# A change to a kernel

A Trainium2 kernel in Tile. Each change is traced through the code before it is run; then its result is given, and at the end why.

## The inputs

From the reference program:

~~~python
D_MODEL = 1024
BATCH = 1
SEQ = 1024
DEPTH = 1
DEC_BATCH = 8
DEC_SEQ = 4
PAST_LEN = 2048
PAGE_SIZE = 128
DN_HEADS = 4
DN_DK = 128
DN_DV = 128
CONV_W = 4
DN_CHUNK = 64
DN_QK = DN_HEADS * DN_DK
DN_V = DN_HEADS * DN_DV
CONV_DIM = 2 * DN_QK + DN_V
SW_GROUPS = ((128, 1), (512, 4), (2048, 16))
SW_HEADS = 4
SW_DH = 64
SW_W = SW_HEADS * SW_DH
SW_BLOCK = 128
IN_SIZES = (DN_QK, DN_QK, DN_V, DN_HEADS, DN_HEADS, DN_V) + (SW_W,) * (3 * len(SW_GROUPS))
IN_DIM = sum(IN_SIZES)
MIX_OUT = DN_V + SW_W
MEM_LEN = 256
MEM_HEADS = 4
MEM_DH = D_MODEL // MEM_HEADS
PEER_HEADS = 8
PEER_NKEYS = 128
PEER_N = PEER_NKEYS * PEER_NKEYS
PEER_DQ = 256
PEER_DHALF = PEER_DQ // 2
PEER_TOPK = 16
PEER_BLOCK = 128
NORM_EPS = 1e-6
kernel_name = 'hymba_deltanet_dilated_peer_step'
F32 = jnp.float32
~~~

The reference program's inputs, by name, type and shape:

~~~text
x_prompt: float32 [1, 1024, 1024]
x_sample: float32 [8, 4, 1024]
state_delta: float32 [1, 8, 4, 128, 128]
state_conv: float32 [1, 8, 3, 1536]
cache_win1: float32 [1, 8, 128, 2, 4, 64]
cache_win2: float32 [1, 8, 512, 2, 4, 64]
cache_win3: float32 [1, 8, 2048, 2, 4, 64]
cache_mem_kv: float32 [1, 8, 256, 2, 4, 256]
mem_prompt: float32 [1, 256, 1024]
g_mix: float32 [1, 1024]
w_in: float32 [1, 1024, 4360]
conv_w: float32 [1, 4, 1536]
a_log: float32 [1, 4]
dt_bias: float32 [1, 4]
g_onorm: float32 [1, 128]
w_out: float32 [1, 768, 1024]
g_memq: float32 [1, 1024]
g_memkv: float32 [1, 1024]
w_mq: float32 [1, 1024, 1024]
w_mkv: float32 [1, 1024, 2048]
w_mo: float32 [1, 1024, 1024]
g_ffn: float32 [1, 1024]
w_pq: float32 [1, 1024, 2048]
sub_keys: float32 [1, 8, 2, 128, 128]
expert_u: float32 [1, 16384, 1024]
expert_v: float32 [1, 16384, 1024]
g_final: float32 [1024]
~~~

## The kernel

This version passes the check below. Parts that the changes do not touch are left out, as marked.

~~~python
from contextlib import ExitStack
from itertools import chain
import numpy as np
import concourse.bacc as bacc
import concourse.bass as bass
import concourse.tile as tile
from concourse import bass_utils, mybir
from concourse._compat import with_exitstack
F32 = mybir.dt.float32
F32R = mybir.dt.float32r
BF16 = mybir.dt.bfloat16
I32 = mybir.dt.int32
U32 = mybir.dt.uint32
AF = mybir.ActivationFunctionType
ALU = mybir.AluOpType
AX = mybir.AxisListType
PSUM = bass.MemoryType.PSUM
DRAM = bass.MemoryType.DRAM
P = 128
D = 1024
KD = 8
NE = 16384
UT = 32
GI = 4
STEPS = (1, 5)
PACE = (1, 2, 2, 2, 2, 2, 2, 2, 2)
RATES = (3100, 3100, 2300, 2300)
EARLY = 28
NDT = 8
NTM = 5
SEQ = 1024
NS = 32
NB = 8
TD = 4
GROUPS = ((0, 256), (256, 512), (768, 256))
SG = 0
DG = 1
ND = GROUPS[DG][1]
COPIES = 4
WB = 3
NTK = 6
GAT = 4
EPS = 1e-6
DH = 64
NEG = -1.0e30
DILS = (1, 4, 16)
WBS = (128, 512, 2048)
LEVELS = (1, 2, 4, 8, 16, 32, 64)
CF_PARTS = (("ident", 128), ("tri", 128), ("mean", 1), ("triS", 32),
            ("sameS", 32), ("ones", 1), ("eps", 2), ("indb", 8))
CB_PARTS = (("bm", 256), ("iota16", 16), ("iota", 128), ("wm", 896), ("wmS", 480), ("lvl", 896), ("capT", 128), ("capN", 128), ("capTS", 32), ("capNS", 32), ("hh", 128))
def _offsets(parts):
    out, o = {}, 0
    for n, w in parts:
        out[n] = (o, w)
        o += w
    return out, o
CF_OFF, CF_N = _offsets(CF_PARTS)
CB_OFF, CB_N = _offsets(CB_PARTS)
def const_arrays():
    f = np.zeros((P, CF_N), np.float32)
    b = np.zeros((P, CB_N), np.float32)
    def cf(n):
        o, w = CF_OFF[n]
        return f[:, o:o + w]
    def cb(n):
        o, w = CB_OFF[n]
        return b[:, o:o + w]
    i = np.arange(P)
    cf("ident")[:] = np.eye(P)
    cf("tri")[:] = i[:, None] <= i[None, :]
    cb("capT")[:] = np.where(i[:, None] <= i[None, :], 0.0, NEG)
# ... lines 73 to 108 left out
class Kern:
    def __init__(self, ctx, tc, I, O):
        self.tc, self.nc, self.I, self.O = tc, tc.nc, I, O
        self.const = ctx.enter_context(tc.tile_pool(name="const", bufs=1))
        self.sb = ctx.enter_context(tc.tile_pool(name="sb", bufs=1))
        self.ps = ctx.enter_context(tc.tile_pool(name="ps", bufs=1, space=PSUM))
        self.dr = ctx.enter_context(tc.tile_pool(name="dr", bufs=1, space=DRAM))
# ... lines 116 to 119 left out
        self.gate = iter(())
        self.busy, self.calls = False, 0
        self.zq = []
    def mm(self, out, lhsT, rhs, **kw):
        x = self.nc.tensor.matmul(out, lhsT, rhs, **kw)
        n = int(np.prod(out.shape[1:]))
        self.work += max(n, 64) * (4 if rhs.dtype == F32 else 1)
        if self.work > self.rate:
            self.work -= self.rate
            traced = self.nc.cur_bb.bb.instructions
            x = next((traced[i] for i in range(len(traced) - 1, -1, -1) if traced[i].engine == mybir.EngineType.DVE))
            self.anchors.append(x)
    def paced(self, steps):
        it = iter(self.anchors)
        while True:
            x = next(it, None)
            with self.tc.issue_after(x) if x is not None else ExitStack():
                if next(steps, self) is self:
                    return
    def t(self, shape, tag, bufs, dt=F32):
        self.uid += 1
        return self.sb.tile(list(shape), dt, tag=tag, name=f"{tag}_{self.uid}", bufs=bufs)
    def p(self, shape, tag="ps", dt=F32):
        self.uid += 1
        bufs = {"ps": 2, "tp": 2, "po": 1, "dl": 3}[tag]
        return self.ps.tile(list(shape), dt, tag=tag, name=f"{tag}_{self.uid}", bufs=bufs)
    def tmp(self, shape=(P, 4, P), dt=F32):
        if int(np.prod(shape[1:])) <= P:
            return self.t(shape, "tms", 4, dt)
        return self.t(shape, "tmp", NTM, dt)
    def dtmp(self, shape=(P, 4, P), dt=F32):
        return self.t(shape, "dtm", NDT, dt)
    def small(self, shape, dt=F32):
        return self.t(shape, "small", 6, dt)
    def dsm(self, shape, dt=F32):
        return self.t(shape, "dsm", 11, dt)
    def sel(self, shape, dt=F32):
        return self.t(shape, "sel", 8, dt)
    def setup(self):
        nc, I = self.nc, self.I
        self.x0 = self.t((P, KD, GROUPS[0][1] + NS), "O", 1)
        self.load_x(0, self.x0)
        cf = self.const.tile([P, CF_N], F32, name="cf")
        nc.sync.dma_start(cf, I["cf"])
        self.C = {n: cf[:, o:o + w] for n, (o, w) in CF_OFF.items()}
        cb = self.const.tile([P, CB_N], BF16, name="cb")
        nc.gpsimd.dma_start(cb, I["cb"])
        self.CB = {n: cb[:, o:o + w] for n, (o, w) in CB_OFF.items()}
        identb = self.const.tile([P, P], BF16, name="identb")
        nc.vector.tensor_copy(identb, self.C["ident"])
        self.identb = identb
        gains = self.const.tile([P, 5, KD], F32, name="gains")
        nc.sync.dma_start(gains, I["gains"])
        self.gains = gains
        gon = self.const.tile([P, P], F32, name="gon")
        nc.sync.dma_start(gon, I["g_onorm"].to_broadcast([P, P]))
        self.gon = gon
        al = self.const.tile([P, 2, 4], F32, name="al")
        nc.sync.dma_start(al[:, 0], I["a_log"].to_broadcast([P, 4]))
        nc.sync.dma_start(al[:, 1], I["dt_bias"].to_broadcast([P, 4]))
        na = self.const.tile([P, 4], F32, name="na")
        nc.scalar.activation(na, al[:, 0], AF.Exp)
        nc.vector.tensor_scalar(na, na, -1.0, None, op0=ALU.mult)
        self.nega, self.dtb = na, al[:, 1]
        cw = self.const.tile([P, 12, 4], F32, name="cw")
        nc.sync.dma_start(cw, I["conv_w"])
        self.cw = cw
        hist = self.const.tile([P, 12, 3], F32, name="hist")
        nc.vector.memset(hist, 0.0)
        self.hist = hist
        S = self.const.tile([P, 4, P], F32, name="Sst")
        nc.vector.memset(S, 0.0)
        self.S = S
        self.hk = self.dr.tile([P, 2, P], F32, name="hk")
        self.hv = self.dr.tile([P, 256], F32, name="hv")
        self.kscr = [None] + [self.dr.tile([P, 2, SEQ], F32, name=f"kscr{g}") for g in (1, 2)]
        self.vscr = [None] + [self.dr.tile([2, P, 4, 256], F32, name=f"vscr{g}") for g in (1, 2)]
        self.hscr = self.dr.tile([SEQ + NS, D], F32, name="hscr")
        self.fscr = self.dr.tile([SEQ + NS, D], F32, name="fscr")
        self.gscr = self.dr.tile([ND // UT, P, P * UT], F32, name="gscr")
        self.tscr = self.dr.tile([2, P, KD, ND], F32, name="tscr")
        self.uscr = self.dr.tile([EARLY, P, ND], F32, name="uscr")
        self.mscr = self.dr.tile([2, P, 2048], F32, name="mscr")
# ... lines 203 to 228 left out
    def operand(self, a, n, kn=KD, tags=(("fr", 1, 3), ("acc", 1, 3), ("oh", 1, 2))):
        if self.gi:
            return ([a[:, k] for k in range(kn)],)
        hi, lo, k = [], self.t((P, kn, n), "A", 1, F32R), 0
        for tag, bufs, m in tags:
            m = min(m, kn - k)
            if m:
                x = self.t((P, m, n), tag, bufs, F32R)
                self.split(a[:, k:k + m, :n], x, lo[:, k:k + m, :n])
                hi += [x[:, j] for j in range(m)]
                k += m
        return hi, [lo[:, k] for k in range(kn)]
    @staticmethod
    def products(x, y):
        pairs = [(x[0], y[0])] if len(x) == 1 else [(x[0], y[0]), (x[0], y[1]), (x[1], y[0])]
        return [(u[k], v[k]) for u, v in pairs for k in range(len(u))]
    def contract(self, q, terms):
        for j, (x, y) in enumerate(terms):
            self.mm(q, x, y, start=j == 0, stop=j == len(terms) - 1)
    def sprinkle(self, k):
        if self.busy:
            return
        self.busy = True
        self.calls += 1
        for _ in range(k if k > 100 else STEPS[self.calls > 9]):
            next(self.gate, None)
        self.busy = False
    def norm_T(self, src, g, n, dst):
        nc, C = self.nc, self.C
        nb = -(-n // P)
# ... lines 259 to 280 left out
    def proj_T(self, w, a, n, m=P):
        q = self.p((P, n))
        self.contract(q[:m], [(x[:, :m], y[:, :n]) for x, y in self.products(w, a)])
        return q[:m]
    def mem_kv(self, a):
        nc, I, O = self.nc, self.I, self.O
        nc.sync.dma_start(a, I["memT"].rearrange("(k p) m -> p k m", p=P))
        self.norm_T(a, 2, 256, a)
        yield
        for i in range(4):
            for j in (i, 4 + i):
                ws = []
                for kh in range(2):
                    w = self.t((P, 4, 256), "zz", 2)
                    nc.sync.dma_start(w, I["w_mkv"][j][:, 4 * kh:4 * kh + 4])
                    ws.append(w)
                dst = self.tmp((P, 2, 256))
                for c in range(2):
                    cs = slice(c * P, (c + 1) * P)
                    q = self.p((P, 256))
                    for k in range(KD):
                        w = ws[k // 4][:, k % 4]
                        if j < 4:
                            self.mm(q, w[:, cs], a[:, k, :256], start=k == 0, stop=k == KD - 1)
                        else:
                            self.mm(q, a[:, k, cs], w, start=k == 0, stop=k == KD - 1)
                    nc.scalar.activation(dst[:, c], q, AF.Copy)
                if j < 4:
                    nc.sync.dma_start(O["p_memk"][:, 2 * i:2 * i + 2], dst)
                else:
                    nc.sync.dma_start(O["p_memv"].rearrange("(m p) c -> p m c", p=P)[:, :, i * 256:(i + 1) * 256], dst)
                nc.sync.dma_start(self.mscr[j // 4, :, i * 512:(i + 1) * 512], dst.rearrange("p a b -> p (a b)"))
            yield
    def load_x(self, gi, h):
        nc, I = self.nc, self.I
        t0, L = GROUPS[gi]
        nc.sync.dma_start(h[:, :, :L], I["xpT"].rearrange("(k p) t -> p k t", p=P)[:, :, t0:t0 + L])
        if gi == SG:
            nc.sync.dma_start(h[:, :, L:L + NS], I["xsT"].rearrange("(k p) t -> p k t", p=P))
    def gates(self, gi, L, n, a):
        nc, I = self.nc, self.I
        gb = self.t((P, 4, 2, 4), "gb", 1)
        w = self.t((P, KD, 8), "wab", 1)
        nc.sync.dma_start(w, I["w_ab"])
        ab = self.tmp((8, n))
        raw = [([x[:, k] for k in range(KD)],) for x in (w, a)]
        nc.scalar.activation(ab, self.proj_T(raw[0], raw[1], n, m=8), AF.Copy)
        nb = L // P
        q = self.p((P, 4, 8))
        x = self.small((P, 4, 8))
        if gi == SG:
            nc.vector.memset(x, 0.0)
        for b in range(nb):
            nc.tensor.transpose(q[:, b], ab[:, b * P:(b + 1) * P], self.C["ident"][:8, :8])
        nc.vector.tensor_copy(x[:, :nb], q[:, :nb])
        if gi == SG:
            nc.tensor.transpose(q[:NS, nb], ab[:, L:], self.C["ident"][:8, :8])
            nc.vector.tensor_copy(x[:NS, nb], q[:NS, nb])
            nb += 1
        x = x[:, :nb]
        nc.scalar.activation(gb[:, :nb, 1], x[:, :, 4:8], AF.Sigmoid)
        y = self.small((P, 4, 4))
        y = y[:, :nb]
        nc.vector.tensor_tensor(y, x[:, :, 0:4], self.dtb[:, None, :].to_broadcast([P, nb, 4]), op=ALU.add)
        e = self.small((P, 4, 4))
        e = e[:, :nb]
        nc.vector.tensor_scalar(e, y, -1.0, None, op0=ALU.mult)
        nc.vector.tensor_tensor(e, e, y, op=ALU.max)
        nc.scalar.activation(e, e, AF.Exp, scale=-1.0)
        nc.scalar.activation(e, e, AF.Ln, bias=1.0)
        nc.vector.scalar_tensor_tensor(e, y, 0.0, e, op0=ALU.max, op1=ALU.add)
        nc.vector.tensor_tensor(gb[:, :nb, 0], e, self.nega[:, None, :].to_broadcast([P, nb, 4]), op=ALU.mult)
        return gb
    def conv(self, gi, L, n, ch, q, y, stc, ncv):
        nc, cw = self.nc, self.cw
        pc = self.tmp((P, 3 + L + (56 if stc is not None else 0)))
        nc.gpsimd.tensor_copy(pc[:, 0:3], self.hist[:, ch])
        nc.scalar.activation(pc[:, 3:3 + L], q[:, :L], AF.Copy)
        nc.gpsimd.tensor_copy(self.hist[:, ch], pc[:, L:L + 3])
        acc = self.tmp((P, n))
        views = [(acc[:, :L], lambda j: pc[:, j:j + L])]
        if gi == SG:
            ps = pc[:, 3 + L:3 + L + 56].rearrange("p (b j) -> p b j", b=NB)
            nc.scalar.activation(ps[:, :, 3:7], q[:, L:].rearrange("p (b j) -> p b j", b=NB), AF.Copy)
            nc.gpsimd.tensor_copy(ps[:, :, 0:3], stc[:, ch])
            nc.gpsimd.tensor_copy(ncv[:, ch], ps[:, :, 4:7])
            views.append((acc[:, L:].rearrange("p (b j) -> p b j", b=NB), lambda j: ps[:, :, j:j + TD]))
        for av, xv in views:
            nc.scalar.activation(av, xv(0), AF.Copy, scale=cw[:, ch, 0:1])
            for j in range(1, 4):
                nc.vector.scalar_tensor_tensor(av, xv(j), cw[:, ch, j:j + 1], av, op0=ALU.mult, op1=ALU.add)
        nc.scalar.activation(y, acc, AF.Silu)
    def delta_in(self, gi, L, n, h, a, stc, ncv, qk_all, vz_all, vzs, ssp):
        nc, C = self.nc, self.C
        nb = L // P
        smp = gi == SG
        w, w2 = self.wtile("w_in", 2 * h), self.wtile("w_in", 2 * h + 1)
        qk = qk_all[:, :, h, :n]
        vz = vz_all[:, :, h]
        for c in range(2):
            self.conv(gi, L, n, 4 * c + h, self.proj_T(w[c], a, n), qk[:, c], stc, ncv)
        if gi == 0:
            zT = self.tmp((P, n))
            nc.scalar.activation(zT, self.proj_T(w2[1], a, n), AF.Copy)
        vT = self.tmp((P, n))
        self.conv(gi, L, n, 8 + h, self.proj_T(w2[0], a, n), vT, stc, ncv)
        zp = self.p((P, 4, P))
        if gi == 0:
            for b in range(nb + smp):
                m = P if b < nb else NS
                nc.tensor.transpose(zp[:m, b], zT[:, b * P:b * P + m], C["ident"])
        for b in range(nb if gi else 0):
            self.contract(zp[:, b], [(x[:, b * P:(b + 1) * P], y) for x, y in self.products(a, w2[1])])
        zt = self.tmp((P, 4, P))
        nc.scalar.activation(zt[:, :nb], zp[:, :nb], AF.Silu)
        nc.vector.tensor_tensor(vz[:, :nb, P:], zt[:, :nb], self.gon[:, None, :].to_broadcast([P, nb, P]), op=ALU.mult)
        if smp:
            nc.scalar.activation(zt[:NS, nb], zp[:NS, nb], AF.Silu)
            nc.vector.tensor_tensor(vzs[:NS, 1, h], zt[:NS, nb], self.gon[:NS], op=ALU.mult)
        vp = self.p((P, 4, P), "dl")
        for b in range(nb + smp):
            m = P if b < nb else NS
            nc.tensor.transpose(vp[:m, b], vT[:, b * P:b * P + m], C["ident"])
        nc.scalar.activation(vz[:, :nb, :P], vp[:, :nb], AF.Copy)
        if smp:
            nc.scalar.activation(vzs[:NS, 0, h], vp[:NS, nb], AF.Copy)
        for c in range(2):
            sq = self.tmp((P, n))
            nc.scalar.activation(sq, qk[:, c], AF.Square)
            for b in range(nb):
                self.mm(ssp[:, c, h, b:b + 1], sq[:, b * P:(b + 1) * P], C["ones"], start=True, stop=True)
            if smp:
                self.mm(ssp[:NS, c, h, nb:nb + 1], sq[:, L:], C["ones"], start=True, stop=True)
    def delta_l2(self, gi, L, n, qk, ssp):
        nc, C = self.nc, self.C
        nb = L // P
        smp = gi == SG
        ss = self.small((P, 2, 4, 4))
        for c, sc, bi in ((0, 128.0, 1), (1, 1.0, 0)):
            nc.scalar.activation(ss[:, c, :, :nb], ssp[:, c, :, :nb], AF.Sqrt, scale=sc, bias=C["eps"][:, bi:bi + 1])
            if smp:
                nc.scalar.activation(ss[:NS, c, :, nb], ssp[:NS, c, :, nb], AF.Sqrt, scale=sc, bias=C["eps"][:NS, bi:bi + 1])
        nc.vector.reciprocal(ss[:, :, :, :nb], ss[:, :, :, :nb])
        if smp:
            nc.vector.reciprocal(ss[:NS, :, :, nb], ss[:NS, :, :, nb])
        for h in range(4):
            for c in (1, 0):
                rb = self.p((P, n))
                for b in range(nb):
                    self.mm(rb[:, b * P:(b + 1) * P], ss[:, c, h, b:b + 1].to_broadcast([P, P]), C["ident"], start=True, stop=True)
                if smp:
                    self.mm(rb[:, L:], ss[:NS, c, h, nb:nb + 1].to_broadcast([NS, P]), C["ident"][:NS, :NS], start=True, stop=True)
                nc.vector.tensor_tensor(qk[:, c, h, :n], qk[:, c, h, :n], rb, op=ALU.mult)
    def delta_core(self, m, kT, qT, g, beta, tri, capT, capN, nlev):
        nc, C = self.nc, self.C
        nb = 4
# ... lines 437 to 457 left out
        G = self.p((P, nb, m), "dl")
        for h in range(nb):
            self.mm(G[:m, h, :], kT[:, h, :], kT[:, h, :], start=True, stop=True)
        L = gN
        for h in range(nb):
            nc.vector.scalar_tensor_tensor(L[:m, h, :], G[:m, h, :], beta[:, h:h + 1], gN[:m, h, :], op0=ALU.mult, op1=ALU.mult)
        A = self.p((P, nb, m), "dl")
# ... lines 465 to 468 left out
        def level(l):
            x = self.dtmp((P, nb, m))
            nc.vector.tensor_tensor(x[:m], L[:m], self.CB["lvl"][:m, None, l * P:l * P + m].to_broadcast([m, nb, m]), op=ALU.mult)
            return x
        def half(x, l, up):
            w = LEVELS[l]
            return x.rearrange("p h (s u j) -> p h s u j", u=2, j=w)[:, :, :, up]
        ident = C["ident"][:m, :m]
# ... lines 477 to 485 left out
        for l in range(1, nlev):
# ... lines 487 to 491 left out
            Y = self.p((P, nb, m), "dl")
# ... lines 493 to 513 left out
    def keys_decayed(self, m, kT, ek):
        nc = self.nc
        kp = self.p((P, 4, P), "dl")
        kd = self.dtmp((P, 4, P))
        for h in range(4):
            nc.tensor.transpose(kp[:m, h, :], kT[:, h, :], self.C["ident"])
        for h in range(4):
            nc.scalar.activation(kd[:m, h], kp[:m, h], AF.Copy, scale=ek[:m, h:h + 1])
        return kd
    def out_norm(self, m, o, zg, dst):
        nc, C = self.nc, self.C
# ... lines 525 to 534 left out
            nc.tensor.transpose(tp[:, h], on[:m, h], C["ident"][:m, :m])
        nc.scalar.activation(dst, tp, AF.Copy)
    def delta_block(self, b, qk, vz, gb, oT):
        nc, C, S = self.nc, self.C, self.S
# ... lines 539 to 542 left out
        dl = self.dsm((P, 4))
# ... lines 544 to 569 left out
        self.out_norm(P, os, vz[:, b, :, P:], oT[:, 0:4, bs])
    def delta_sample(self, L, qk, vzs, gb, oT):
        nc, C, I, O = self.nc, self.C, self.I, self.O
        m = NS
# ... lines 574 to 581 left out
        gi = self.dsm((P, 4, NB))
# ... lines 583 to 585 left out
        dl = self.dsm((P, 4, NB))
# ... lines 587 to 622 left out
        smp = gi == SG
# ... lines 624 to 657 left out
        nb, lq = (L // P, P) if g == 0 else (4, L // 4)
# ... lines 659 to 694 left out
    def win_outputs_p(self, g, kt, vt):
        nc, O = self.nc, self.O
        L = GROUPS[2][1]
# ... lines 698 to 713 left out
    def tokview(ap, g):
        if g == 0:
            return ap
        if g == 1:
            return ap.rearrange("p (i r) -> p r i", r=4)
        return ap.rearrange("p (i s c) -> p s i c", s=4, c=4)
    @staticmethod
    def blkview(ap, g):
        if g == 0:
            return ap
        if g == 1:
            return ap.rearrange("p (r i) -> p r i", r=4)
        return ap.rearrange("p (s i c) -> p s i c", s=4, c=4)
    @staticmethod
    def win_blocks(g, gi, nb):
        if g == 0:
            bs = [[0]] if gi == 0 else []
            o = len(bs)
            return bs + [list(range(b, min(b + 2, nb))) for b in range(o, nb, 2)]
        return [[0, 1], [2, 3]]
    def win_prompt(self, g, gi, L, wq, kt, vt, oT, run):
        nc, C = self.nc, self.C
# ... lines 736 to 738 left out
        nb, lq = (L // P, P) if g == 0 else (4, L // 4)
# ... lines 740 to 780 left out
                            nc.tensor.transpose(tp[:r, c, :], e[:lq, j, o:o + r], C["ident"][:lq, :lq])
# ... lines 782 to 793 left out
        nc, C = self.nc, self.C
# ... lines 795 to 800 left out
            nc.tensor.transpose(q[:, b, :], ml[:lq, b], C["ident"][:lq, :lq])
# ... lines 802 to 805 left out
            nc.tensor.transpose(q[:, b], rows[:, b * P:(b + 1) * P], C["ident"][:8, :8])
# ... lines 807 to 834 left out
    def diag(self, pr, t8, srcs):
        nc = self.nc
        z = self.tmp((P, 8, 64))
        nc.gpsimd.memset(z, 0.0)
        zf = z.rearrange("p t c -> p (t c)")
        for rows, hh, src in srcs:
            o = hh * NS + 8 * t8
            nc.vector.tensor_copy(zf[rows, o:o + 65 * 7 + 1:65], src[:, 8 * t8:8 * t8 + 8])
        return z
    def diag_b(self, srcs):
        nc = self.nc
        z = self.tmp((P, NB, 64))
        nc.gpsimd.memset(z, 0.0)
        for rows, hh, src in srcs:
            for b in range(NB):
                nc.vector.tensor_copy(z[rows, b, hh * NS + b * TD:hh * NS + (b + 1) * TD], src[:, b * TD:(b + 1) * TD])
        return z
# ... lines 852 to 881 left out
        nc, C, I = self.nc, self.C, self.I
# ... lines 883 to 885 left out
        nc.scalar.activation(e, s, AF.Exp, bias=nm[:, :1], accum_out=l[:, :1])
        tp = self.p((P, 2, P))
        pn = self.tmp((P, 2, P))
        nc.tensor.transpose(tp[:, 0, :], e[:, :P], C["ident"])
        nc.tensor.transpose(tp[:NS, 1, :], e[:, P:], C["ident"])
# ... lines 891 to 905 left out
        O, M, d = run
# ... lines 907 to 920 left out
        nc.scalar.activation(O, O, AF.Copy, scale=w[:, 0:1])
        nc.vector.scalar_tensor_tensor(O, op, w[:, 1:2], O, op0=ALU.mult, op1=ALU.add)
    def ztile(self):
        return self.zq.pop(0) if self.zq else self.t((P, 8, P), "zz", 2)
    def win_sample_out(self, L, run, oT):
        nc, C = self.nc, self.C
        O, _, d = run
        nc.vector.reciprocal(d, d)
        om = self.tmp((P, P))
        nc.vector.scalar_tensor_tensor(om, O, d, self.CB["hh"], op0=ALU.mult, op1=ALU.mult)
        tp = self.p((P, P))
        nc.tensor.transpose(tp, om, C["ident"])
        o2 = self.tmp((P, P))
        nc.scalar.activation(o2, tp, AF.Copy)
        for pr in range(2):
            nc.vector.tensor_tensor(oT[:, 4 + pr, L:], o2[:, pr * DH:pr * DH + NS], o2[:, pr * DH + NS:(pr + 1) * DH], op=ALU.add)
    def win_outputs_s(self, g, ks, vs):
        nc, C, O = self.nc, self.C, self.O
        tp = self.p((P, 2, P))
        kr = self.tmp((P, 2, P))
        for c in range(2):
            nc.tensor.transpose(tp[:NS, c, :], ks[:, c, :], C["ident"])
        nc.scalar.activation(kr[:NS], tp[:NS], AF.Copy)
        w = WBS[g]
        out = O[f"s_win{g}"]
        for b in range(NB):
            nc.sync.dma_start(out[b, w - TD:, 0, :], kr[b * TD:(b + 1) * TD].rearrange("p a b -> p (a b)"))
            nc.sync.dma_start(out[b, w - TD:, 1, :], vs[b * TD:(b + 1) * TD])
    def win_copies(self):
        for g in range(3):
            w = WBS[g]
            step = 256
            for b in range(NB):
                for r in range(0, w - TD, step):
                    e = min(r + step, w - TD)
                    yield self.O[f"s_win{g}"][b, r:e], self.I[f"cache_win{g}"][b, r + TD:e + TD]
    def copy_after(self, ins, count=COPIES):
        for _ in range(count):
            c = next(self.copies, None)
            if c is not None:
                with self.tc.issue_after(ins):
                    self.nc.sync.dma_start(*c)
    def add_proj(self, name, kn, src, n, h):
        nc = self.nc
        for i in range(4):
            ws = self.wtile(name, i, kn)
            for c in range(2):
                d = h[:, 2 * i + c, :n]
                nc.vector.tensor_tensor(d, d, self.proj_T(ws[c], src, n), op=ALU.add)
    def mem_attn(self, gi, L, n, a, h, mq):
        nc, C, I = self.nc, self.C, self.I
        nb = L // P
# ... lines 973 to 996 left out
                        nc.tensor.transpose(tp[:, m, j, :], e[:, j, m, :], C["ident"])
# ... lines 998 to 1004 left out
    def softmax_rows(self, s, e):
        nc = self.nc
        nn = s.shape[1]
        mx = self.small((P, nn))
        nc.vector.tensor_reduce(mx, s, axis=AX.X, op=ALU.max, negate=True)
        l = self.small((P, nn))
        for j in range(nn):
            nc.scalar.activation(e[:, j], s[:, j], AF.Exp, bias=mx[:, j:j + 1], accum_out=l[:, j:j + 1])
        nc.vector.reciprocal(l, l)
        for j in range(nn):
            nc.scalar.activation(e[:, j], e[:, j], AF.Copy, scale=l[:, j:j + 1])
    def mem_sample(self, L, mq):
        nc, C, I = self.nc, self.C, self.I
        bm = self.CB["bm"].rearrange("p (b t) -> p b t", b=NB)
        qz = []
        for hd in range(4):
            z = self.dtmp((P, 2, NB, NS))
            for c in range(2):
                nc.vector.tensor_tensor(z[:, c], mq[:, 2 * hd + c, None, L:L + NS].to_broadcast([P, NB, NS]), bm, op=ALU.mult)
            qz.append(z)
        s = self.p((P, 256), "po")
        for b in range(NB):
            ks = self.halves_load(I["cmk"][b].rearrange("p (x k) m -> p x k m", x=2), b)
            for hd in range(4):
                for c in range(2):
                    self.mm(s[hd * NS:(hd + 1) * NS], qz[hd][:, c, b], ks[hd // 2][:, 2 * (hd % 2) + c, :],
                                     start=b == 0 and c == 0, stop=b == NB - 1 and c == 1, skip_group_check=True)
        e = self.dtmp((P, 2, P))
        self.softmax_rows(s[:, None, :], e.rearrange("p a b -> p (a b)")[:, None, :])
        tp = self.p((P, 2, P), "dl")
        for m in range(2):
            nc.tensor.transpose(tp[:, m, :], e[:, m, :], C["ident"])
        pz = []
        for hd in range(4):
            z = self.dtmp((P, 2, NB, NS))
            for m in range(2):
                nc.vector.tensor_tensor(z[:, m], tp[:, m, None, hd * NS:(hd + 1) * NS].to_broadcast([P, NB, NS]), bm, op=ALU.mult)
            pz.append(z)
        o = self.p((P, 256), "po")
        for b in range(NB):
            vs = self.halves_load(I["cmv"][b], b)
            for hd in range(4):
                for m in range(2):
                    self.mm(o[hd * NS:(hd + 1) * NS], pz[hd][:, m, b], vs[m][:, hd], start=b == 0 and m == 0,
                                     stop=b == NB - 1 and m == 1, skip_group_check=True)
        os = self.dtmp((P, 2, P))
        nc.scalar.activation(os.rearrange("p a b -> p (a b)"), o, AF.Copy)
        tp2 = self.p((P, 2, P), "dl")
        for c in range(2):
            nc.tensor.transpose(tp2[:, c, :], os[:, c, :], C["ident"])
        for hd in range(4):
            nc.scalar.activation(mq[:, 2 * hd:2 * hd + 2, L:L + NS], tp2[:, :, hd * NS:(hd + 1) * NS], AF.Copy)
    def halves_load(self, src, b):
        r = []
        for x in range(2):
            j = (2 * b + x) % 8
            if j == 0:
                self.mem4 = self.t((P, 4, 4, 256), "A", 1)
            y = self.mem4[:, j] if j < 4 else self.t((P, 4, 256), ("wk", "wv")[j % 2], 2)
            self.nc.sync.dma_start(y, src[:, x])
            r.append(y)
        return r
    def top16(self, jobs):
        nc = self.nc
        for src, vals, idx, _ in jobs:
            nc.vector.max(out=vals[:, 0:8], in_=src)
        for src, vals, idx, _ in jobs:
            nc.vector.max_index(idx[:, 0:8], vals[:, 0:8], src)
        for src, vals, idx, w in jobs:
            nc.vector.match_replace(out=w, in_to_replace=vals[:, 0:8], in_values=src, imm_value=-3.0e38)
        for src, vals, idx, w in jobs:
            nc.vector.max(out=vals[:, 8:16], in_=w)
        for src, vals, idx, w in jobs:
            nc.vector.max_index(idx[:, 8:16], vals[:, 8:16], w)
    def peer_route(self, gi, L, n, f, hres):
        nc, C = self.nc, self.C
        nb = L // P
        blocks = [(P, b * P) for b in range(nb)] + ([(NS, L)] if gi == SG else [])
        nt = len(blocks)
        f = self.operand(f, n, tags=(("wk", 2, 3), ("wk", 2, 3), ("wv", 2, 2)))
        self.spare = "dtm", NDT, 512
        eid, gate = self.t((P, 8, nt, 16), "eid", 2, I32), self.t((P, nt, 8, 16), "gate", 2)
        for h in range(8):
            yield
            w = self.wtile("w_pq", h)
            sk = self.t((P, 2, P), "sk", 1)
# ... lines 1091 to 1093 left out
            for c in range(2):
                qt = self.tmp((P, n))
                nc.scalar.activation(qt, self.proj_T(w[c], f, n), AF.Copy)
                s = self.p((P, 4, P))
                st = self.tmp((P, 4, P))
                for b, (m, c0) in enumerate(blocks):
                    self.mm(s[:m, b, :], qt[:, c0:c0 + m], sk[:, c, :], start=True, stop=True)
                nc.scalar.activation(st[:, :nb], s[:, :nb], AF.Copy)
                if gi == SG:
                    nc.scalar.activation(st[:NS, nb], s[:NS, nb], AF.Copy)
# ... lines 1104 to 1111 left out
        for b, (m, c0) in enumerate(blocks):
            self.softmax_gate(m, gate[:, b])
        self.picks[gi] = [(eid[:, :, b], gate[:, b].rearrange("p h k -> p (h k)")) for b in range(nt)]
    def select(self, m, sv, si, eid, cv):
        nc, C = self.nc, self.C
        nb = sv.shape[1]
# ... lines 1118 to 1146 left out
        nc.vector.tensor_tensor(i12.rearrange("p n t k -> p (n t) k"), ohv[..., 0], ohv[..., 1], op=ALU.add)
        nc.vector.scalar_tensor_tensor(eid, i12[:, :, 0], 128.0, i12[:, :, 1], op0=ALU.mult, op1=ALU.add)
    def softmax_gate(self, m, cv):
        nc = self.nc
        mx = self.sel((P, 8))
        nc.vector.tensor_copy(mx[:m], cv[:m, :, 0])
        nc.vector.tensor_tensor(cv[:m], cv[:m], mx[:m, :, None].to_broadcast([m, 8, 16]), op=ALU.subtract)
        nc.scalar.activation(cv[:m], cv[:m], AF.Exp)
        sm = self.sel((P, 8))
        nc.vector.tensor_reduce(sm[:m], cv[:m], axis=AX.X, op=ALU.add)
        nc.vector.reciprocal(sm[:m], sm[:m])
        nc.vector.tensor_tensor(cv[:m], cv[:m], sm[:m, :, None].to_broadcast([m, 8, 16]), op=ALU.mult)
    def row(self):
        return self.t((P, D), "gat", GAT)
    def gather(self, src, idx, dst):
        return self.nc.gpsimd.indirect_dma_start(out=dst, out_offset=None, in_=src,
                                          in_offset=bass.IndirectOffsetOnAxis(ap=idx, axis=0))
    def experts(self, fr, eid, gate, acc):
        nc, I = self.nc, self.I
        hid = self.t((P, P), "hid", 1)[:, :gate.shape[1]]
        for s in range(gate.shape[1]):
            u = self.row()
            self.gather(I["expert_u"], eid[:, s // 16, s % 16:s % 16 + 1], u)
            nc.vector.tensor_tensor_reduce(out=u, in0=u, in1=fr, scale=1.0, scalar=0.0, op0=ALU.mult, op1=ALU.add,
                                           accum_out=hid[:, s:s + 1])
            yield
        nc.scalar.activation(hid, hid, AF.Gelu_apprx_tanh)
        nc.vector.tensor_tensor(hid, hid, gate, op=ALU.mult)
        yield from self.experts_v(eid, hid, acc)
    def split(self, x, hi, lo):
        nc = self.nc
        nc.scalar.activation(hi, x, AF.Copy)
        nc.vector.tensor_tensor(lo, x, hi.bitcast(F32), op=ALU.subtract)
    def gate_dense(self, route):
        nc, C = self.nc, self.C
        yield from route
        i1g, i2 = self.t((P, 2, ND), "vzs", 1), self.t((P, ND), "cv", 1)
        for b, (eid, gate) in enumerate(self.picks[DG]):
            c0, m = b * P, P
            x = self.dtmp((P, 2, P), I32)
            xf = self.dtmp((P, 2, P))
            for c, (op, v) in enumerate(((ALU.logical_shift_right, 7), (ALU.bitwise_and, 127))):
                nc.vector.tensor_scalar(x[:m, c].rearrange("p (h k) -> p h k", k=16), eid[:m], v, None, op0=op)
            nc.scalar.activation(xf[:m], x[:m], AF.Copy)
            q = self.p((P, 3, m), "dl")
            for c, y in enumerate((xf[:m, 0], gate[:m], xf[:m, 1])):
                nc.tensor.transpose(q[:, c], y, C["ident"][:m, :m])
            nc.scalar.activation(i1g[:, :, c0:c0 + m], q[:, :2], AF.Copy)
            nc.scalar.activation(i2[:, c0:c0 + m], q[:, 2], AF.Copy)
            yield
        for sub in range(ND // UT):
            st = self.t((P, P, UT), "C", 1)
            for t4 in range(0, UT, 4):
                r = min(4, UT - t4)
                o1, o2 = self.dtmp(), self.dtmp()
                for j in range(r):
                    t = sub * UT + t4 + j
                    i1, g = (i1g[:, c, t:t + 1] for c in range(2))
                    nc.scalar.activation(o2[:, j], self.CB["iota"], AF.Abs, bias=i2[:, t:t + 1], scale=-1.0)
                    nc.vector.tensor_scalar(o1[:, j], self.CB["iota"], i1, g, op0=ALU.is_equal, op1=ALU.mult)
                nc.scalar.activation(o2[:, :r], o2[:, :r], AF.Relu, scale=-1.0, bias=1.0)
                q = self.p((P, 4, P), "dl")
                for j in range(r):
                    self.mm(q[:, j], o2[:, j], o1[:, j], start=True, stop=True)
                nc.scalar.activation(st[:, :, t4:t4 + r].rearrange("p u t -> p t u"), q[:, :r], AF.Copy)
                yield
            nc.sync.dma_start(self.gscr[sub], st.rearrange("p u t -> p (u t)"))
    def expert_up(self, e, fh, fl):
        nc = self.nc
        u = self.t((P, KD, P), "wv", 2)
        nc.sync.dma_start(u, self.I["expert_uT"][e])
        uh, ul = self.t((P, KD, P), "wk", 2, F32R), self.t((P, KD, P), "zz", 2, F32R)
        self.split(u, uh, ul)
        q = self.p((P, ND))
        ops = [(x[:, k], y[:, k]) for x, y in ((uh, fh), (uh, fl), (ul, fh)) for k in range(KD)]
        for j, (x, y) in enumerate(ops):
            self.mm(q, x, y, start=j == 0, stop=j == len(ops) - 1)
        x = self.tmp((P, ND))
        nc.scalar.activation(x, q, AF.Gelu_apprx_tanh)
        return x
    def dense(self, route):
        nc, I = self.nc, self.I
        fl, fh = self.t((P, KD, ND), "B", 1, F32R), self.t((P, KD, ND), "C", 1, F32R)
        last = self.t((P, ND), "vzs", 1)
        for k in range(KD):
            x = self.tmp((P, ND))
            nc.sync.dma_start(x, self.tscr[0, :, k])
            self.split(x, fh[:, k], fl[:, k])
        self.rate = RATES[2]
        side = route
        early = {e: i for i, e in enumerate(e for e in range(P) if e * EARLY // P != (e + 1) * EARLY // P)}
        for e, i in early.items():
            for _ in range(PACE[i // 4] if i % 4 == 0 and i // 4 < len(PACE) else 0):
# ... lines 1240 to 1243 left out
        self.rate = RATES[3]
        accs = [self.p((P, ND), tag) for tag in ("tp", "tp", "dl", "dl", "dl", "po", "ps")]
        def gelu(e):
            if e not in early:
                return self.expert_up(e, fh, fl)
            x = self.tmp((P, ND))
            nc.sync.dma_start(x, self.uscr[early[e]])
            return x
# ... lines 1252 to 1284 left out
        return h
    def experts_v(self, eid, c, acc):
        nc = self.nc
        for s in range(c.shape[1]):
            v = self.row()
            self.gather(self.I["expert_v"], eid[:, s // 16, s % 16:s % 16 + 1], v)
            nc.vector.scalar_tensor_tensor(acc, v, c[:, s:s + 1], acc, op0=ALU.mult, op1=ALU.add)
            yield
    def finish(self, acc, out):
        nc = self.nc
        m = acc.shape[0]
        gf = self.t((P, D), "gat", GAT)[:m]
        nc.gpsimd.dma_start(gf, self.I["g_final"].to_broadcast([m, D]))
        junk = self.t((P, D), "gat", GAT)[:m]
        ss = self.t((P, 1), "fs", 2)[:m]
        nc.scalar.activation(junk, acc, AF.Square, accum_out=ss)
        nc.scalar.activation(ss, ss, AF.Sqrt, scale=1.0 / D, bias=self.C["eps"][:m, :1])
        nc.vector.reciprocal(ss, ss)
        nc.vector.scalar_tensor_tensor(acc, acc, ss, gf, op0=ALU.mult, op1=ALU.mult)
        nc.gpsimd.dma_start(out, acc)
    def finish_T(self, h):
        t0, L = GROUPS[DG]
        self.norm_T(h, 4, ND, h)
        for b in range(L // P):
            self.rows(h, b * P, P, self.O["y_p"], t0 + b * P)
    def store_rows(self, src, gi, scr):
        t0, L = GROUPS[gi]
        for b in range(L // P):
            self.rows(src, b * P, P, scr, t0 + b * P)
        if gi == SG:
            self.rows(src, L, NS, scr, SEQ)
    def rows(self, src, c0, m, scr, r0):
        nc = self.nc
        for q4 in range(2):
            q = self.p((P, 4, P))
            for k in range(4):
                nc.tensor.transpose(q[:m, k, :], src[:, 4 * q4 + k, c0:c0 + m], self.C["ident"])
            st = self.tmp()
            nc.scalar.activation(st[:m], q[:m], AF.Copy)
            nc.sync.dma_start(scr[r0:r0 + m, q4 * 512:(q4 + 1) * 512], st[:m].rearrange("p a b -> p (a b)"))
    def base(self, gi):
        nc, I, O, C = self.nc, self.I, self.O, self.C
        self.gi = gi
        self.spare = "gat", GAT, 1024
        smp = gi == SG
        t0, L = GROUPS[gi]
        nb = L // P
        n = L + (NS if smp else 0)
        if gi == 2:
            ah = self.t((P, 2, KD, n), "A", 1)
        a = self.x0 if gi == 0 else self.t((P, KD, n), "C", 1) if gi == 1 else ah[:, 0]
        if gi:
            self.load_x(gi, a)
        self.norm_T(a, 0, n, a)
        stc = ncv = None
        if smp:
            stc, ncv = (x for x in [self.t((P, 2, 12, NB, 3), "cv", 1)] for x in (x[:, 0], x[:, 1]))
            srun = self.t((P, P), "so", 1), self.t((P, 2), "sm", 1), self.t((P, 1), "sd", 1)
            nc.sync.dma_start(stc, I["state_conv"])
        gb = self.gates(gi, L, n, a)
        a = self.operand(a, n)
        run = []
        o, b = self.t((P, 6 * n + 1024 * smp), "O", 1), self.t((P, 4096 if gi == 2 else 8 * n + 1024 * smp), "B", 1)
        oT = o[:, :6 * n].rearrange("p (k t) -> p k t", k=6)
        qk = b[:, :8 * n].rearrange("p (c h t) -> p c h t", c=2, h=4)
        c = self.t((P, 4096), "A" if gi == 1 else "C", 1) if gi < 2 else b[:, 2048:]
        vz = c[:, :nb * 1024].rearrange("p (b h x) -> p b h x", b=nb, h=4)
        vzs = self.t((P, 2, 4, P), "vzs", 1) if smp else None
        self.zq = [x[:, w * n:].rearrange("p (b t) -> p b t", b=8) for x, w in ((o, 6), (b, 8))] if smp else []
        mem = self.mem_kv(c[:, 2048:].rearrange("p (k m) -> p k m", k=KD)) if gi == 0 else iter(())
        def windows(i):
            wq, kt, vt, ks, vs = self.win_proj(i, gi, L, n, a)
            self.win_prompt(i, gi, L, wq, kt, vt, oT, run)
            if smp:
                self.win_sample(i, self.s_scores(i, L, wq, ks), vs, srun)
        next(mem, None)
        ssp = self.p((P, 2, 4, 4), "dl")
        for h in range(4):
            self.delta_in(gi, L, n, h, a, stc, ncv, qk, vz, vzs, ssp)
        self.delta_l2(gi, L, n, qk, ssp)
        next(mem, None)
        for i in range(3):
            for j in (((0,), (1,), ()), ((0, 1), (2,), (3,)))[nb > 2][i]:
                self.delta_block(j, qk, vz, gb, oT)
            if i == 1 and smp:
                self.delta_sample(L, qk, vzs, gb, oT)
            windows(i)
            next(mem, None)
        if gi == 2:
            nc.sync.dma_start(O["p_convT"], self.hist)
            nc.sync.dma_start(O["p_delta"].rearrange("h k v -> k h v"), self.S)
        if smp:
            nc.sync.dma_start(O["s_convT"], ncv)
            self.win_sample_out(L, srun, oT)
# ... lines 1379 to 1397 left out
        return self.peer_route(gi, L, n, f, h)
    def peer(self, gi, sel):
        nc, O = self.nc, self.O
        t0, L = GROUPS[gi]
        for b in range(L // P):
            r0 = t0 + b * P
            fr = self.t((P, D), "fr", 1)
            nc.gpsimd.dma_start(fr, self.fscr[r0:r0 + P])
            acc = self.t((P, D), "acc", 1)
            nc.gpsimd.dma_start(acc, self.hscr[r0:r0 + P])
            yield from self.experts(fr, *sel[b], acc)
            self.finish(acc, O["y_p"][r0:r0 + P])
    def peer_samples(self, eid, gate):
        nc = self.nc
        m, r0 = NS, SEQ
        parts = P // m
        slots = P // parts
        e4, g4 = self.t((P, slots), "e4", 1, I32), self.t((P, slots), "g4", 1)
        fr, acc = self.t((P, D), "fr", 1), self.t((P, D), "acc", 1)
        nc.gpsimd.memset(acc, 0.0)
        nc.gpsimd.dma_start(acc[:m], self.hscr[r0:r0 + m])
        for j in range(parts):
            rows = slice(j * m, (j + 1) * m)
            heads = slice(j * 8 // parts, (j + 1) * 8 // parts)
            nc.vector.tensor_copy(e4[rows].rearrange("p (h k) -> p h k", k=16), eid[:m, heads])
            nc.vector.tensor_copy(g4[rows], gate[:m, j * slots:(j + 1) * slots])
            nc.gpsimd.dma_start(fr[rows], self.fscr[r0:r0 + m])
        e4 = e4.rearrange("p (h k) -> p h k", k=16)
        yield from self.experts(fr, e4, g4, acc)
        for j in range(1, parts):
            part = self.row()[:m]
            nc.scalar.activation(part, acc[j * m:(j + 1) * m], AF.Copy)
            nc.vector.tensor_tensor(acc[:m], acc[:m], part, op=ALU.add)
        self.finish(acc[:m], self.O["y_s"])
    def run(self):
        self.setup()
        self.copies = self.win_copies()
        self.picks = {}
        for gi in range(3):
            route = self.base(gi)
            if gi == 2:
                self.sprinkle(1000)
                self.finish_T(self.dense(route))
                break
            if gi == 0:
                for _ in route:
                    pass
                self.work, self.anchors = 0, []
            else:
                self.calls = 0
                self.rate = RATES[1]
                self.gate = self.gate_dense(route)
        self.paced(chain(self.peer(0, self.picks[0]), self.peer_samples(*self.picks[0][2]), self.peer(2, self.picks[2])))
def _tiles(w, m=P):
    k, n = w.shape
    return np.ascontiguousarray(w.reshape(k // P, P, n // m, m).transpose(2, 1, 0, 3))
def host_inputs(a):
    a = {k: np.asarray(v) for k, v in a.items()}
    r = {}
    r["cf"], r["cb"] = const_arrays()
    r["xpT"] = np.ascontiguousarray(a["x_prompt"][0].T)
    r["xsT"] = np.ascontiguousarray(a["x_sample"].reshape(NS, D).T)
    w = a["w_in"][0]
    cols = []
    for h in range(4):
# ... lines 1463 to 1498 left out
OUTS = {
# ... lines 1500 to 1527 left out
def hymba_kernel(ctx: ExitStack, tc: tile.TileContext, I, O):
    Kern(ctx, tc, I, O).run()
def kernel(**inputs):
    arrays = host_inputs(inputs)
    nc = bacc.Bacc("TRN2", target_bir_lowering=False, num_devices=1)
    I = {n: nc.dram_tensor(n, a.shape, mybir.dt.from_np(a.dtype), kind="ExternalInput").ap() for n, a in arrays.items()}
    O = {n: nc.dram_tensor(n, s, F32, kind="ExternalOutput").ap() for n, s in OUTS.items()}
    with tile.TileContext(nc, schedule_with_timeline_sim=True) as tc:
        hymba_kernel(tc, I, O)
    r = bass_utils.run_bass_kernel_spmd(nc, [arrays], core_ids=[0])
    return host_outputs(r.results[0])
~~~

## The check

Each version is built for the chip and then run in the instruction-level simulator with its race detector on. The run must end, and the outputs must be finite and agree with the reference within bounds. A version can fail by a data race, a semaphore race, a deadlock, NaN or inf, wrong values, a read of memory that it has not written, or a refusal by the build. The simulator fills memory that was never written with NaN and refuses most reads of bytes that still belong to an earlier tile. Tile gives a tile its slot at its first write; tiles of one tag take their slots in the order in which the code first writes them, while other ready work may be reordered; a deadlock over slots is found when the kernel is built.

## Change 1, to the kernel above

~~~diff
--- before.py
+++ after.py
@@ -33,7 +33,7 @@
 NB = 8
 TD = 4
 GROUPS = ((0, 256), (256, 512), (768, 256))
-SG = 0
+SG = 2
 DG = 1
 ND = GROUPS[DG][1]
 COPIES = 4
@@ -157,7 +157,7 @@
         return self.t(shape, "sel", 8, dt)
     def setup(self):
         nc, I = self.nc, self.I
-        self.x0 = self.t((P, KD, GROUPS[0][1] + NS), "O", 1)
+        self.x0 = self.t((P, KD, GROUPS[0][1]), "O", 1)
         self.load_x(0, self.x0)
         cf = self.const.tile([P, CF_N], F32, name="cf")
         nc.sync.dma_start(cf, I["cf"])
@@ -386,11 +386,11 @@
         self.conv(gi, L, n, 8 + h, self.proj_T(w2[0], a, n), vT, stc, ncv)
         zp = self.p((P, 4, P))
         if gi == 0:
-            for b in range(nb + smp):
-                m = P if b < nb else NS
-                nc.tensor.transpose(zp[:m, b], zT[:, b * P:b * P + m], C["ident"])
-        for b in range(nb if gi else 0):
-            self.contract(zp[:, b], [(x[:, b * P:(b + 1) * P], y) for x, y in self.products(a, w2[1])])
+            for b in range(nb):
+                nc.tensor.transpose(zp[:, b], zT[:, b * P:(b + 1) * P], C["ident"])
+        for b in range(nb + smp if gi else 0):
+            m = P if b < nb else NS
+            self.contract(zp[:m, b], [(x[:, b * P:b * P + m], y) for x, y in self.products(a, w2[1])])
         zt = self.tmp((P, 4, P))
         nc.scalar.activation(zt[:, :nb], zp[:, :nb], AF.Silu)
         nc.vector.tensor_tensor(vz[:, :nb, P:], zt[:, :nb], self.gon[:, None, :].to_broadcast([P, nb, P]), op=ALU.mult)
@@ -1057,10 +1057,8 @@
     def halves_load(self, src, b):
         r = []
         for x in range(2):
-            j = (2 * b + x) % 8
-            if j == 0:
-                self.mem4 = self.t((P, 4, 4, 256), "A", 1)
-            y = self.mem4[:, j] if j < 4 else self.t((P, 4, 256), ("wk", "wv")[j % 2], 2)
+            j = 2 * b + x
+            y = self.t((P, 4, 256), ("wk", "wv")[j % 2], 2)
             self.nc.sync.dma_start(y, src[:, x])
             r.append(y)
         return r
@@ -1180,37 +1178,35 @@
     def gate_dense(self, route):
         nc, C = self.nc, self.C
         yield from route
-        i1g, i2 = self.t((P, 2, ND), "vzs", 1), self.t((P, ND), "cv", 1)
         for b, (eid, gate) in enumerate(self.picks[DG]):
-            c0, m = b * P, P
+            i1g, i2 = self.t((P, 2, P), "i1", 1), self.t((P, P), "i2", 1)
             x = self.dtmp((P, 2, P), I32)
             xf = self.dtmp((P, 2, P))
             for c, (op, v) in enumerate(((ALU.logical_shift_right, 7), (ALU.bitwise_and, 127))):
-                nc.vector.tensor_scalar(x[:m, c].rearrange("p (h k) -> p h k", k=16), eid[:m], v, None, op0=op)
-            nc.scalar.activation(xf[:m], x[:m], AF.Copy)
-            q = self.p((P, 3, m), "dl")
-            for c, y in enumerate((xf[:m, 0], gate[:m], xf[:m, 1])):
-                nc.tensor.transpose(q[:, c], y, C["ident"][:m, :m])
-            nc.scalar.activation(i1g[:, :, c0:c0 + m], q[:, :2], AF.Copy)
-            nc.scalar.activation(i2[:, c0:c0 + m], q[:, 2], AF.Copy)
+                nc.vector.tensor_scalar(x[:, c].rearrange("p (h k) -> p h k", k=16), eid, v, None, op0=op)
+            nc.scalar.activation(xf, x, AF.Copy)
+            q = self.p((P, 3, P), "dl")
+            for c, y in enumerate((xf[:, 0], gate, xf[:, 1])):
+                nc.tensor.transpose(q[:, c], y, C["ident"])
+            nc.scalar.activation(i1g, q[:, :2], AF.Copy)
+            nc.scalar.activation(i2, q[:, 2], AF.Copy)
             yield
-        for sub in range(ND // UT):
-            st = self.t((P, P, UT), "C", 1)
-            for t4 in range(0, UT, 4):
-                r = min(4, UT - t4)
-                o1, o2 = self.dtmp(), self.dtmp()
-                for j in range(r):
-                    t = sub * UT + t4 + j
-                    i1, g = (i1g[:, c, t:t + 1] for c in range(2))
-                    nc.scalar.activation(o2[:, j], self.CB["iota"], AF.Abs, bias=i2[:, t:t + 1], scale=-1.0)
-                    nc.vector.tensor_scalar(o1[:, j], self.CB["iota"], i1, g, op0=ALU.is_equal, op1=ALU.mult)
-                nc.scalar.activation(o2[:, :r], o2[:, :r], AF.Relu, scale=-1.0, bias=1.0)
-                q = self.p((P, 4, P), "dl")
-                for j in range(r):
-                    self.mm(q[:, j], o2[:, j], o1[:, j], start=True, stop=True)
-                nc.scalar.activation(st[:, :, t4:t4 + r].rearrange("p u t -> p t u"), q[:, :r], AF.Copy)
-                yield
-            nc.sync.dma_start(self.gscr[sub], st.rearrange("p u t -> p (u t)"))
+            for sub in range(P // UT):
+                st = self.t((P, P, UT), "C", 1)
+                for t4 in range(0, UT, 4):
+                    o1, o2 = self.dtmp(), self.dtmp()
+                    for j in range(4):
+                        t = sub * UT + t4 + j
+                        i1, g = (i1g[:, c, t:t + 1] for c in range(2))
+                        nc.scalar.activation(o2[:, j], self.CB["iota"], AF.Abs, bias=i2[:, t:t + 1], scale=-1.0)
+                        nc.vector.tensor_scalar(o1[:, j], self.CB["iota"], i1, g, op0=ALU.is_equal, op1=ALU.mult)
+                    nc.scalar.activation(o2, o2, AF.Relu, scale=-1.0, bias=1.0)
+                    q = self.p((P, 4, P), "dl")
+                    for j in range(4):
+                        self.mm(q[:, j], o2[:, j], o1[:, j], start=True, stop=True)
+                    nc.scalar.activation(st[:, :, t4:t4 + 4].rearrange("p u t -> p t u"), q, AF.Copy)
+                    yield
+                nc.sync.dma_start(self.gscr[b * (P // UT) + sub], st.rearrange("p u t -> p (u t)"))
     def expert_up(self, e, fh, fl):
         nc = self.nc
         u = self.t((P, KD, P), "wv", 2)
@@ -1344,13 +1340,13 @@
         gb = self.gates(gi, L, n, a)
         a = self.operand(a, n)
         run = []
-        o, b = self.t((P, 6 * n + 1024 * smp), "O", 1), self.t((P, 4096 if gi == 2 else 8 * n + 1024 * smp), "B", 1)
+        o, b = self.t((P, 6 * n + 1024 * smp), "O", 1), self.t((P, 8 * n + 2048 * (gi == 2)), "B", 1)
         oT = o[:, :6 * n].rearrange("p (k t) -> p k t", k=6)
         qk = b[:, :8 * n].rearrange("p (c h t) -> p c h t", c=2, h=4)
-        c = self.t((P, 4096), "A" if gi == 1 else "C", 1) if gi < 2 else b[:, 2048:]
+        c = self.t((P, 4096), "A" if gi == 1 else "C", 1) if gi < 2 else b[:, 8 * n:]
         vz = c[:, :nb * 1024].rearrange("p (b h x) -> p b h x", b=nb, h=4)
         vzs = self.t((P, 2, 4, P), "vzs", 1) if smp else None
-        self.zq = [x[:, w * n:].rearrange("p (b t) -> p b t", b=8) for x, w in ((o, 6), (b, 8))] if smp else []
+        self.zq = [x[:, w * n:].rearrange("p (b t) -> p b t", b=8) for x, w in ((o, 6),)] if smp else []
         mem = self.mem_kv(c[:, 2048:].rearrange("p (k m) -> p k m", k=KD)) if gi == 0 else iter(())
         def windows(i):
             wq, kt, vt, ks, vs = self.win_proj(i, gi, L, n, a)
@@ -1447,7 +1443,7 @@
                 self.calls = 0
                 self.rate = RATES[1]
                 self.gate = self.gate_dense(route)
-        self.paced(chain(self.peer(0, self.picks[0]), self.peer_samples(*self.picks[0][2]), self.peer(2, self.picks[2])))
+        self.paced(chain(self.peer(0, self.picks[0]), self.peer(2, self.picks[2]), self.peer_samples(*self.picks[2][2])))
 def _tiles(w, m=P):
     k, n = w.shape
     return np.ascontiguousarray(w.reshape(k // P, P, n // m, m).transpose(2, 1, 0, 3))
~~~

### Trace

1. The hunks, in order.
 - `SG = 2`: the sample rows move from group 0 to group 2. n becomes 256, 512 and 288 for the three groups.
 - `setup`: `x0` (tag `O`) shrinks to (P, 8, 256).
 - `delta_in`: the z transposes at gi 0 lose the sample block. The `contract` branch gains one, into `zp[:m, b]`.
 - `halves_load`: the `mem4` tile in tag `A` goes. Every half uses `wk` or `wv`.
 - `gate_dense`: `i1g` and `i2` move from tags `vzs` and `cv` to new tags `i1` and `i2`, now per 128-token block, with the `sub` loop nested inside.
 - `base`: tile `b` (tag `B`) becomes 8n + 2048 words at gi 2, `c` starts at 8n, and `zq` keeps only the tail of `o`.
 - `run`: `peer_samples` goes last and takes `picks[2][2]`.

2. `SG` and `x0`. `load_x(0, self.x0)` writes `h[:, :, :L]` with L = 256, and the sample part needs `gi == SG`, now false. So x0 is filled exactly, and `norm_T(a, 0, n, a)` has n = 256. At gi 2, `ah` is (P, 2, 8, 288). `load_x` fills columns 0–255, then 256–287 from `xsT`, so all 288 columns of `ah[:, 0]` are written before the norm. Closed.

3. `delta_in` at gi 0: nb = 2, smp False. `zT` is (P, 256), blocks 0 and 1 are transposed, and `zp[:, :2]` is read. At gi 1, smp is False, so b = 0..3 with m = 128, as before. At gi 2, b = 0, 1, 2. The last trip has m = 32 and `x[:, 256:288]`: lhsT [128, 32], rhs [128, 128], output `zp[:32, 2]`.
 - Could `products` give mismatched operands? `operand` returns a one-element tuple when `self.gi` is nonzero, so only `(x[0], y[0])` pairs arise, 8 products per block, the same form as the full blocks.
 - Do the groups share accumulation badly? `zp` is 512 fp32 wide, one bank. The Trainium skill's PSUM page says a first matmul clears the written-bits of the whole bank in the quadrants it writes, and warns about two open groups. Each `contract` runs from `start` to `stop` before the next block, and matmuls complete in program order, so no open group is cut. The reads `zp[:, :2]` and `zp[:NS, 2]` lie within what was written. Closed.

4. `conv` at gi 2: `pc` is 3 + 256 + 56 = 315 words. `ps` takes 259..314. Its columns 3..6 come from `q[:, 256:]` and 0..2 from `stc`. `hist` takes `pc[:, 256:259]`, the last prompt columns, before `p_convT` is stored. Groups 0 and 1 pass `stc = None`, allocate 3 + L and skip the sample part. `vzs`, `stc`, `ncv` and `srun` are all made under `smp`. Closed.

5. `base` layout at gi 2, n = 288. `b` has 2304 + 2048 = 4352 words. `qk` is words 0–2303, `c` is 2304–4351 and `vz` needs 2·1024 = 2048: an exact fit without overlap. At gi 0, `b` is 2048 words and `c` is a tag `C` tile of 4096: vz takes 2048 and `mem_kv` the rest, 8·256 = 2048. At gi 1, `b` is 4096 = 8·512. `o` at gi 2 has 1728 + 1024, and its tail makes one `zq` view of (P, 8, 128).
 - Can the lost second view cause a shortage? `ztile` falls back to tag `zz`, two slots of the same shape. Its callers are left out. The old code reached `zz` too once its two views were gone, if it made further calls; nothing printed shows three live at once. Left as a small risk.

6. `halves_load` in `mem_sample`. b = 0: x = 0 gives j = 0, `wk`; x = 1 gives j = 1, `wv`. b = 4: j = 8, 9. b = 7: j = 14, 15. Each b takes one slot of each two-slot tag, and `ks` or `vs` is read by that b's matmuls before the second next b needs the slot.
 - Could something hold `wk` or `wv` across the loop? The old code also rotated through both slots of each for its j = 4..7, so the demand on those tags is no wider. Removing `mem4` matters, because `A` has one slot and `ah` occupies it at gi 2. Closed.

7. `gate_dense` values. Block b = 0 fills `i1g` [128, 2, 128] and `i2` [128, 128] from all of `q`, then sub = 0..3 reads t = 0..127. For b = 3, sub = 3: t ends at 96 + 28 + 3 = 127 and the store goes to `gscr[15]`, of 16 entries. The old global index t = b·128 + local named the same token, and sub = 4b + local the same entry. `eid` at gi 1 has full 128-row blocks, so dropping `[:m]` changes nothing. ScalarE takes a [128, 1] bias and VectorE two [128, 1] fp32 scalars, as before. Yields: 4 + 16·8 = 132 again.

8. `gate_dense` slots while `base(2)` is traced.
 - `i1` and `i2` have one slot each. Block 1's first write waits for block 0's last read, traced earlier. No later event is needed.
 - `st` takes `C`, which gi 2 does not use in printed lines before `fh` in `dense`, after `sprinkle(1000)` drains the gate.
 - `vzs` and `cv` are now held by the samples in `base(2)`; the gate no longer asks for them. Had it kept them, the single slots would have clashed.
 - Does interleaving with sample code, new here, exhaust `dtm` or `dl`? `x`, `xf`, `o1`, `o2` and `q` are all finished before each yield, so nothing in those tags is carried across. `mem_sample` as printed has no `sprinkle` inside: `qz` four, `e` one, then `pz` four as `qz` frees, within eight. `delta_sample` and `win_sample` are left out, so a live count at a sprinkle there cannot be formed.

9. Routing. `peer_route` at gi 0 gives nt = 2, at gi 1 nt = 4, at gi 2 nt = 3, so `picks[2][2]` exists and `picks[0]` has the two entries that `peer(0)` indexes. `eid` and `gate` have two slots. Group 2 needs a third tile: group 1's is read last in the drained gate, so it frees without the paced work, which holds group 0's. `early` has 28 entries and i // 4 runs 0..6, so the visible pace offers 1 + 6·2 = 13 advances against 9 needed; the loop body is partly left out.

10. Paced order: `peer(0)`, `peer(2)`, `peer_samples`. The samples read `hscr` and `fscr` rows 1024–1055; `store_rows` writes these under `gi == SG`, now in `base(2)`, traced before `paced`. The calls to it are left out. `fr` and `acc` have one slot, and each user finishes through `finish` or its last expert before the next. Anchors precede the steps in the trace, so `issue_after` points backwards. No cycle.

11. Space. `A`: 2·8·288·4 = 18432 bytes against 16384. `B`: `am` is 2·8·288·4 = 18432 bytes against 16384. `i1` and `i2`: 1024 + 512. Growth of these tags is 5632 bytes per partition. `O` stays at 3072 words from gi 1, `vzs` at 4096 bytes and `cv` at 2304. The printed large tags come to roughly 165 KB plus about 11 KB of constants, against the about 208 KiB that the Trainium skill's SBUF page gives as usable. The window tiles and select's tiles are left out, so the total cannot be formed.

12. Weighing. No printed line yields a wrong value, an unwritten read or a cycle. The residual risks are space (5632 bytes more in `A`, `B`, `i1` and `i2`) and slot pressure from the gate interleaving with the unseen sample code. The riskiest new access is the sample z block in `zp[:32, 2]`, closed by `m = P if b < nb else NS` with matching reads. The forecast is a pass.

Verdict before the run: it passes the check (chance of passing: 77 in 100).

### Result

The version passed the check.

## Why change 1 passed

A near version read memory that it had not written, or went out of bounds:

~~~text
RuntimeError: Attempt to read data for psum tensor ps_1800_9145 (id: 563) accessed memory that's potentially conflicting with
  - ps_1762_8955 (line 145, id: 559)
  - ps_1793_9092 (line 145, id: 561)
~~~

From that version to this one:

~~~diff
--- before.py
+++ after.py
@@ -387,9 +387,9 @@
         zp = self.p((P, 4, P))
         if gi == 0:
-            for b in range(nb + smp):
-                m = P if b < nb else NS
-                nc.tensor.transpose(zp[:m, b], zT[:, b * P:b * P + m], C["ident"])
-        for b in range(nb if gi else 0):
-            self.contract(zp[:, b], [(x[:, b * P:(b + 1) * P], y) for x, y in self.products(a, w2[1])])
+            for b in range(nb):
+                nc.tensor.transpose(zp[:, b], zT[:, b * P:(b + 1) * P], C["ident"])
+        for b in range(nb + smp if gi else 0):
+            m = P if b < nb else NS
+            self.contract(zp[:m, b], [(x[:, b * P:b * P + m], y) for x, y in self.products(a, w2[1])])
         zt = self.tmp((P, 4, P))
         nc.scalar.activation(zt[:, :nb], zp[:, :nb], AF.Silu)
~~~

The place most exposed is the z gate of the samples. With `SG = 2`, `smp` is true at gi 2, and `delta_in` runs `nc.scalar.activation(zt[:NS, nb], zp[:NS, nb], AF.Silu)` with nb = 2.

The near version wrote sample blocks only under `if gi == 0:`, where `smp` is now false. At gi 2 its `range(nb if gi else 0)` filled blocks 0 and 1. Block 2 of `zp` was then read unwritten.

The passing lines use `range(nb + smp if gi else 0)` and `m = P if b < nb else NS`. Trip b = 2 multiplies `x[:, 256:288]` into `zp[:32, 2]`, exactly the part read.

The message says `psum tensor ps_1800_9145` was read where `ps_1762_8955` and `ps_1793_9092` conflict. `zp` has the default tag `ps`, with two PSUM slots, so stale bytes of earlier `ps` tiles fit. The message does not name the reading line; that it is this Silu is likely, because only these lines differ.

The deciding rule is the checker's: it refuses most reads of bytes still belonging to an earlier tile. The loop bounds in the code supply the fact. On a chip the near version would likely have taken leftover PSUM data into the samples' gate; not run.

The trace in hindsight. Step 3 decided it: the third trip at gi 2 with m = 32, tied to the reads `zp[:, :2]` and `zp[:NS, 2]`; step 12 rightly named this the riskiest access. Recounts agree: 315 words in `pc`, 4352 words in `b`, 132 yields, 13 advances against 9.

Step 5 (callers of `ztile`), step 6's remark that removing `mem4` matters, step 8 (sample code interleaved with the gate), step 10 (calls to `store_rows`) and step 11 (space total) rested on left-out lines. The pass settles the doubts over slots and space for this build. Step 8's clash over `vzs` and `cv`, had they been kept, is not run.

To carry over. When work moves to another loop group, check each branch keyed on the group number as well as on the moved flag, and match every block read from a PSUM tile to a write in that group.
